# A change to a kernel

A Trainium2 kernel in Tile for eight cores. Each change is traced through the code before it is run; then its result is given, and at the end why.

## The inputs

From the reference program:

~~~python
D_MODEL = 2048
BATCH = 1
SEQ = 256
DEPTH = 1
CTX_LEN = 256
GRID_W = 64
MLA_HEADS = 8
QK_NOPE_DIM = 128
QK_ROPE_DIM = 64
V_HEAD_DIM = 128
Q_LORA_RANK = 512
KV_LORA_RANK = 256
MLA_WIDTH = MLA_HEADS * V_HEAD_DIM
ATTN_SCALE = (QK_NOPE_DIM + QK_ROPE_DIM) ** -0.5
ROPE_BASE = 10000.0
Q_BLOCK = 128
CONV_WIDTH = D_MODEL - MLA_WIDTH
CONV_K = 3
Q_END = Q_LORA_RANK
KV_END = Q_END + KV_LORA_RANK
KR_END = KV_END + QK_ROPE_DIM
IN_COLS = KR_END + 3 * CONV_WIDTH
N_EXPERTS = 32
N_EXPERT_GROUPS = 4
TOPK_GROUPS = 2
TOP_K = 4
EXPERT_FF = 256
SHARED_FF = 512
ROUTED_SCALE = 2.5
N_MOD = 6
NORM_EPS = 1e-6
kernel_name = "hybrid_mla_shortconv_moe_dit_block"
_drawn_inputs = setup_float32
def setup_float32(seed: int = 0) -> dict:
    key = jax.random.key(0)
    ks = jax.random.split(key, 26)
    f32 = jnp.float32
    def nrm(k, shape, s):
        return jax.random.normal(k, shape, f32) * s
    def gain(k, shape):
        return 1.0 + 0.02 * jax.random.normal(k, shape, f32)
    d = D_MODEL
    return {
        "x": nrm(ks[0], (BATCH, SEQ, d), 1.0),
        "c": nrm(ks[1], (BATCH, d), 1.0),
        "ctx": nrm(ks[2], (BATCH, CTX_LEN, d), 1.0),
        "c_ctx": nrm(ks[3], (d,), 1.0),
        "w_mod": nrm(ks[4], (DEPTH, d, N_MOD * d), 0.5 * d ** -0.5),
        "b_mod": nrm(ks[5], (DEPTH, N_MOD * d), 0.02),
        "attn_norm": gain(ks[6], (DEPTH, d)),
        "w_in": nrm(ks[7], (DEPTH, d, IN_COLS), d ** -0.5),
        "q_a_norm": gain(ks[8], (DEPTH, Q_LORA_RANK)),
        "w_q_b": nrm(ks[9], (DEPTH, Q_LORA_RANK, MLA_HEADS * (QK_NOPE_DIM + QK_ROPE_DIM)), Q_LORA_RANK ** -0.5),
        "kv_a_norm": gain(ks[10], (DEPTH, KV_LORA_RANK)),
        "w_kv_b": nrm(ks[11], (DEPTH, KV_LORA_RANK, MLA_HEADS * (QK_NOPE_DIM + V_HEAD_DIM)), KV_LORA_RANK ** -0.5),
        "conv_w": nrm(ks[12], (DEPTH, CONV_K, CONV_WIDTH), CONV_K ** -0.5),
        "o_norm_mla": gain(ks[13], (DEPTH, MLA_WIDTH)),
        "o_norm_conv": gain(ks[14], (DEPTH, CONV_WIDTH)),
        "w_out": nrm(ks[15], (DEPTH, d, d), d ** -0.5),
        "ffn_norm": gain(ks[16], (DEPTH, d)),
        "w_router": nrm(ks[17], (DEPTH, d, N_EXPERTS), d ** -0.5),
        "router_bias": nrm(ks[18], (DEPTH, N_EXPERTS), 0.01),
        "w_exp_gate": nrm(ks[19], (DEPTH, N_EXPERTS, d, EXPERT_FF), d ** -0.5),
        "w_exp_up": nrm(ks[20], (DEPTH, N_EXPERTS, d, EXPERT_FF), d ** -0.5),
        "w_exp_down": nrm(ks[21], (DEPTH, N_EXPERTS, EXPERT_FF, d), EXPERT_FF ** -0.5),
        "w_sh_gate": nrm(ks[22], (DEPTH, d, SHARED_FF), d ** -0.5),
        "w_sh_up": nrm(ks[23], (DEPTH, d, SHARED_FF), d ** -0.5),
        "w_sh_down": nrm(ks[24], (DEPTH, SHARED_FF, d), SHARED_FF ** -0.5),
        "final_norm": gain(ks[25], (d,)),
    }
def setup_float32(seed=0):
    import zlib
    import numpy as np
    out = dict(_drawn_inputs(seed))
    spreads = {}
    factors = {'attn_norm': 3.251,
     'q_a_norm': 7.341,
     'o_norm_mla': 3.425,
     'o_norm_conv': 3.056,
     'final_norm': 2.717}
    for name, (base, spread) in spreads.items():
        noise = np.random.default_rng([zlib.crc32(name.encode()), seed]).standard_normal(out[name].shape)
        drawn = base * np.exp(spread * noise) if base else spread * noise
        out[name] = __import__('jax').numpy.asarray(drawn.astype(out[name].dtype))
    for name, factor in factors.items():
        out[name] = (out[name] * factor).astype(out[name].dtype)
    return out
def setup_inputs():
    return {k: jnp.asarray(v).astype(jnp.bfloat16) for k, v in setup_float32(0).items()}
~~~

## The kernel

This version passes the check below. Parts that the changes do not touch are left out, as marked.

~~~python
import numpy as np
import ml_dtypes
from concourse import mybir
import concourse.bass as bass
CORES = ("core_a", "core_b", "hbm")
BF = mybir.dt.bfloat16
HF = mybir.dt.float16
F32 = mybir.dt.float32
ALU = mybir.AluOpType
AF = mybir.ActivationFunctionType
AX = mybir.AxisListType
GROUPS = [list(range(8))]
EPS = 1e-6
ATTN_SCALE = 192.0 ** -0.5
def input_shard_spec():
    return {
        "x": (None, None, CORES),
        "ctx": (None, None, CORES),
        "attn_norm": (None, CORES),
        "ffn_norm": (None, CORES),
        "o_norm_mla": (None, CORES),
        "o_norm_conv": (None, CORES),
# ... lines 23 to 34 left out
CAP = 128
def _const_bf16():
    i = np.arange(128)
    ident = np.eye(128)
    fold = (i[:, None] % 64 == i[None, :] % 64).astype(np.float64)
    blk = (i[:, None] // 8 == i[None, :] // 8).astype(np.float64)
    sel = (i[:, None] == i[None, :] % 8).astype(np.float64)
    ones = np.ones((128, 128))
    tri = (i[:, None] < i[None, :]).astype(np.float64)
    iota = np.broadcast_to(np.arange(CAP), (128, CAP))
    return np.concatenate([ident, fold, blk, sel, ones, tri, iota], axis=1).astype(ml_dtypes.bfloat16)
def _rope_table():
    t = np.arange(256)
    inv = 10000.0 ** (-np.arange(16) / 16.0)
    row = (t // 64)[None, :] * inv[:, None]
    col = (t % 64)[None, :] * inv[:, None]
    ang = np.concatenate([row, row, col, col], axis=0)
    out = np.zeros((128, 512), np.float16)
    out[0:64, 0:256] = 1.0
    out[0:64, 256:512] = np.cos(ang)
    out[64:128, 256:512] = np.sin(ang)
    return out
def kernel(tc, ins, outs):
    nc = tc.nc
    V, S, G, T = nc.vector, nc.scalar, nc.gpsimd, nc.tensor
    pid = nc.partition_id()
    cb_d = nc.inline_tensor(_const_bf16(), name="const_bf")
    cs_d = nc.inline_tensor(_rope_table(), name="const_rope")
    sync_dep = mybir.DependencyInfo(mybir.DependencyClass.Sync, mybir.DependencyReason.DATA)
    with (
        tc.sbuf_pool(name="sb", bufs=1) as sb,
        tc.sbuf_pool(name="wring", bufs=12) as wr_pool,
        tc.psum_pool(name="ps", bufs=8) as pp,
    ):
        def bank(name, dt=F32):
            return pp.tile([128, 512 if dt == F32 else 1024], dt, tag="bank", name=name)
        def wtile(name):
            return wr_pool.tile([128, 4096], BF, tag="W", name=name)
        def load(out, in_, after=None):
            i = nc.sync.dma_start(out=out, in_=in_)
            if after is not None:
                tc.add_manual_dep(i.ins, after.ins.name, sync_dep, reason="load order")
            return i
        sq8 = sb.tile([128, 8, 4], F32, name="sq8")
        mb = sb.tile([128, 5120], HF, name="mb")
        recvm = mb[:, 0:2560].rearrange("p (r f) -> p r f", r=8)
        fullm = mb[:, 2560:5120].rearrange("p (r f) -> p r f", r=8)
        nxa = sb.tile([128, 8, 512], HF, name="nxa")
        oca = sb.tile([128, 8, 130], F32, name="oca")
        oma = sb.tile([128, 8, 130], F32, name="oma")
        gf8 = sb.tile([8, 256], HF, name="gf8")
        rla = sb.tile([128, 8, 102], F32, name="rla")
        hz = sb.tile([128, 512], HF, name="hz")
        htk = sb.tile([128, 8, 512], HF, name="htk")
        h2t = mb[:, 0:4096].rearrange("p (k f) -> p k f", k=16)
        zrf = nxa[:].rearrange("p r f -> p (r f)")
        zr = [zrf[:, t * 2048 : t * 2048 + 2048].rearrange("p (r f) -> p r f", r=8) for t in range(2)]
        finf = mb[:, 0:4096].bitcast(BF)
        fin = [finf[:, t * 2048 : t * 2048 + 2048].rearrange("p (r f) -> p r f", r=8) for t in range(2)]
        shared = [
            sq8[:], recvm, fullm, nxa[:], oca[:], oma[:], gf8[:], rla[:], hz[:], htk[:],
            zr[0], zr[1], fin[0], fin[1],
        ]
        slot = dict(zip((0, 1, 2, 3, 4, 5, 7, 8, 9, 10, 12, 13, 14, 15), range(14)))
        cx = sb.tile([128, 4, 256], BF, name="cx")
        load(cx[:, 2:4, :], ins["x"][0].rearrange("(t p) d -> p t d", p=128))
        cb = sb.tile([128, 768 + CAP], BF, name="cb")
        S.dma_start(out=cx[:, 0:2, :], in_=ins["ctx"][0].rearrange("(t p) d -> p t d", p=128))
        cv = sb.tile([128, 2, 16], BF, name="cv")
        S.dma_start(out=cv[:, 0, :], in_=ins["c"][0].rearrange("(p k) -> p k", p=128))
        S.dma_start(out=cv[:, 1, :], in_=ins["c_ctx"][:].rearrange("(p k) -> p k", p=128))
        wm_view = ins["w_mod"][0].rearrange("(p k) (j c) -> j p k c", p=128, j=6)
        wmod = {}
        def load_mod(j, after=None):
            wmod[j] = wtile(f"wm{j}")
            load(
                wmod[j][:].rearrange("p (k c) -> p k c", k=16), wm_view[j][:, :, bass.ds(pid * 256, 256)], after
            )
        load_mod(1)
        S.dma_start(out=cb[:], in_=cb_d[:])
        vrow = sb.tile([14, 128], BF, name="vrow")
        vrow2 = sb.tile([13, 128], BF, name="vrow2")
# ... lines 117 to 129 left out
        ident, fold, blk = cb[:, 0:128], cb[:, 128:256], cb[:, 256:384]
        sel8, ones, tri = cb[0:8, 384:512], cb[:, 512:640], cb[:, 640:768]
        iota = cb[:, 768 : 768 + CAP]
        mhalf = sb.tile([128, 8], F32, name="mhalf")
        V.memset(mhalf[:], -0.5)
        onesh = sb.tile([128, 128], HF, name="onesh")
        V.memset(onesh[:], 1.0)
        def rpow(ap, n):
            G.tensor_tensor(ap, ap, mhalf[:, 0:n], ALU.pow)
        def mean_eps(out, in_, n):
            V.tensor_scalar(out, in_, 1.0 / n, EPS, ALU.mult, ALU.add)
        with tc.collective(replica_groups=GROUPS, shared_outs=shared, sems=14) as cc, tc.manual_schedule():
            sems = list(cc.sems)
            def exchange(i, dst, src, **kw):
                inc = cc.remote_dma_broadcast_einops(dst, src, remote_sem=sems[slot[i]], **kw)
                return lambda: cc.wait_inc(sems[slot[i]], inc, acquire=[shared[slot[i]]])
            warmw = sb.tile([128, 512], HF, name="warmw")
            G.memset(warmw[:], 0.0)
            def warm(n, name):
                b = bank(name)
                for _ in range(n):
                    T.matmul(b[:], lhsT=warmw[:, 0:128], rhs=warmw[:], start=True, stop=True)
            warm(17, "warm_a")
            ssq = sb.tile([128, 4], F32, name="ssq")
            junk = sb.tile([128, 256], F32, name="junk")
            junk2 = sb.tile([128, 256], F32, name="junk2")
# ... lines 156 to 161 left out
            wi = sb.tile([128, 2, 832], BF, name="wi", tag="x_wi")
            load(wi[:], ins["w_in"][0][bass.ds(pid * 256, 256), 0:832].rearrange("(j p) c -> p j c", p=128))
            cs = sb.tile([128, 512], HF, name="cs", tag="x_cs")
            wkv = sb.tile([128, 2, 256], BF, name="wkv", tag="x_wkv")
            load(wkv[:], ins["w_kv_b"][0].rearrange("(n p) c -> p n c", p=128))
            wq = sb.tile([128, 4, 192], BF, name="wq", tag="x_wq")
# ... lines 168 to 175 left out
            def load_conv(g, after=None):
                load(wic[g], wc_view[:, :, bass.ds(pid * 128 + (832 + 1024 * g), 128)], after)
# ... lines 178 to 180 left out
            th = sb.tile([128, 2, 16], F32, name="th")
            S.activation(th[:], cv[:], AF.Exp, scale=-1.0)
            V.tensor_scalar(th[:], th[:], 1.0, None, ALU.add)
            V.reciprocal(th[:], th[:])
            sc = sb.tile([128, 16, 2], HF, name="sc")
            V.tensor_tensor(sc[:].rearrange("p k v -> p v k"), th[:], cv[:], ALU.mult)
            identh = sb.tile([128, 128], HF, name="identh")
            V.tensor_copy(identh[:], ident)
            pv = bank("pv", BF)
            vc = sb.tile([128, 48], F32, name="vc")
            def mod_mm(js, nv, name):
                pm = bank(name)
                for a, j in enumerate(js):
                    wj = wmod[j][:].rearrange("p (k c) -> p k c", k=16)
                    for t in range(2):
                        o = pm[:, (a * 2 + t) * nv : (a * 2 + t) * nv + nv]
                        for k in range(16):
                            T.matmul(
                                o, lhsT=wj[:, k, t * 128 : t * 128 + 128], rhs=sc[:, k, 0:nv],
                                start=(k == 0), stop=(k == 15),
                            )
                return pm
            def mod_out(pm, js, nv, name):
                res = sb.tile([128, len(js), 2, nv], F32, name=name + "s")
                for a, j in enumerate(js):
                    for v in range(nv):
                        V.tensor_tensor(
                            res[:, a, :, v],
                            pm[:, a * 2 * nv : (a + 1) * 2 * nv].rearrange("p (t v) -> p t v", v=nv)[:, :, v],
                            vc[:, 2 * j : 2 * j + 2], ALU.add,
                        )
                return res
            def bcast_cols(dst, col, n):
                for t in range(n):
                    V.tensor_scalar(dst[:, t, :], identh[:], col[:, t : t + 1], None, ALU.mult)
            p1 = mod_mm([1], 2, "p1")
            T.transpose(pv[:, 0:14], vrow[:], cb[0:14, 0:14])
            wait0()
            rx = sb.tile([128, 4], F32, name="rx")
            V.tensor_reduce(rx[:], sq8[:].rearrange("p r t -> p t r"), AX.X, ALU.add)
            mean_eps(rx[:], rx[:], 2048.0)
            rpow(rx[:], 4)
            dgx = sb.tile([128, 4, 128], HF, name="dgx", tag="x_dgx")
            S.copy(vc[:, 0:14], pv[:, 0:14])
            bcast_cols(dgx, rx, 4)
            m1 = mod_out(p1, [1], 2, "m1")
            s1 = sb.tile([128, 2, 2], F32, name="s1")
            for v in range(2):
                V.scalar_tensor_tensor(s1[:, :, v], m1[:, 0, :, v], 1.0, vc[:, 12:14], ALU.add, ALU.mult)
            warm(6, "warm_b")
            pxn = [bank("pxn0"), bank("pxn1")]
            for j in range(2):
                for t in range(4):
                    T.matmul(
                        pxn[j][:, t * 128 : t * 128 + 128], lhsT=cx[:, t, j * 128 : j * 128 + 128], rhs=dgx[:, t, :],
                        start=True, stop=True,
                    )
            p0 = mod_mm([0], 2, "p0")
            warm(3, "warm_c")
            m0 = mod_out(p0, [0], 2, "m0")
            nx = sb.tile([128, 2, 2, 256], HF, name="nx", tag="x_nx")
            for v, g in ((1, 0), (0, 1)):
                V.tensor_scalar(
                    nx[:, g, 0, :], pxn[0][:, g * 256 : g * 256 + 256],
                    s1[:, 0, v : v + 1], m0[:, 0, 0, v : v + 1], ALU.mult, ALU.add,
                )
                S.activation(
# ... lines 248 to 250 left out
            wkr = sb.tile([128, 2, 128], BF, name="wkr")
            def with_rot(dst, src):
                G.tensor_copy(dst[:, :, 0:64], src)
                d4 = dst[:, :, 64:128].rearrange("p n (b h f) -> p n b h f", b=2, h=2)
                s4 = src.rearrange("p n (b h f) -> p n b h f", b=2, h=2)
                for b in range(2):
                    G.tensor_scalar(d4[:, :, b, 0, :], s4[:, :, b, 1, :], -1.0, None, ALU.mult)
                    G.tensor_copy(d4[:, :, b, 1, :], s4[:, :, b, 0, :])
            with_rot(wkr[:], wi[:, :, 768:832])
            pm = sb.tile([128, 2560], HF, name="pm", tag="tD")
            last = None
            for n in (0, 1, 2):
                b = bank(f"pkv{n}")
                for j in range(2):
                    w = wi[:, j, 512 + n * 128 : 640 + n * 128] if n < 2 else wkr[:, j, :]
                    T.matmul(b[:], lhsT=w, rhs=nx[:, :, j, :], start=(j == 0), stop=(j == 1))
                if n != 1:
                    S.copy(pm[:, n * 512 : n * 512 + 512], b[:])
                else:
                    V.tensor_copy(pm[:, n * 512 : n * 512 + 512], b[:])
            for n2 in range(2):
                b = bank(f"pq{n2}")
                for h in range(2):
                    n = n2 * 2 + h
                    for j in range(2):
# ... lines 276 to 278 left out
                        )
                (V.tensor_copy if n2 else S.copy)(pm[:, 1536 + n2 * 512 : 2048 + n2 * 512], b[:])
            wait1 = exchange(1, recvm, pm[:], rearrange="R p (S f) -> S p R f")
            wait3 = exchange(3, nxa[:], nx[:, 1].rearrange("p j f -> p (j f)"), repeat="R p f -> S p R f")
            pv2 = bank("pv2", BF)
            T.transpose(pv2[:, 0:13], vrow2[:], cb[0:13, 0:13])
            V.tensor_copy(vc[:, 14:27], pv2[:, 0:13])
            wqs = sb.tile([128, 4, 192], HF, name="wqs", tag="x_wqs")
            for n in range(4):
                V.tensor_scalar(wqs[:, n, :], wq[:, n, :], vc[:, 16 + n : 17 + n], None, ALU.mult)
            wqr = sb.tile([128, 4, 128], HF, name="wqr", tag="x_wqr")
            with_rot(wqr[:], wqs[:, :, 128:192])
            dgc = sb.tile([128, 3, 128], HF, name="dgc")
            bcast_cols(dgc, vc[:, 24:27], 3)
            wkvs = sb.tile([128, 2, 256], HF, name="wkvs", tag="x_wkvs")
            for n in range(2):
                V.tensor_scalar(wkvs[:, n, :], wkv[:, n, :], vc[:, 20 + n : 21 + n], None, ALU.mult)
            warm(8, "warm_d")
            wait1()
            bm = bank("bm")
            for r in range(8):
                T.matmul(bm[:, 0:320], lhsT=identh[:], rhs=recvm[:, r, :], start=(r == 0), stop=(r == 7))
            redm = sb.tile([128, 320], HF, name="redm")
            rd = V.tensor_copy(redm[:], bm[:, 0:320])
            wait2 = exchange(2, fullm, redm[:], repeat="R p f -> S p R f")
            load_conv(0, rd)
            wo = wtile("wo")
            wo3 = wo[:].rearrange("p (n c) -> p n c", n=16)
            load(wo3, ins["w_out"][0].rearrange("(n p) c -> p n c", p=128), rd)
            load_mod(2, rd)
            wsh = wtile("wsh")
            wsg = wsh[:, 0:2048].rearrange("p (n c) -> p n c", n=16)
            wsd = wsh[0:64, 2048:4096]
            load(wsg[:, :, 0:64], ins["w_sh_gate"][0].rearrange("(n p) e -> p n e", p=128))
            warm(6, "warm_e")
            wait3()
            conv_bank = {}
            def conv_mm(g):
                conv_bank[g] = bank(f"cv{g}")
                for k in range(16):
                    T.matmul(
                        conv_bank[g][:, 0:256], lhsT=wic[g][:, k, :], rhs=nxa[:, k // 2, (k % 2) * 256 : (k % 2) * 256 + 256],
                        start=(k == 0), stop=(k == 15),
                    )
            conv_mm(1)
            gc = sb.tile([128, 256], F32, name="gc", tag="x_dgx")
            wait2()
            fm = fullm.rearrange("p r f -> p (r f)")
            fq = fm[:, 1536:2560]
            fsq = sb.tile([128, 2560], BF, name="fsq", tag="tD")
            V.tensor_tensor(fsq[:, 0:512], fm[:, 0:512], fm[:, 0:512], ALU.mult)
            S.activation(fsq[:, 512:1024], fm[:, 512:1024], AF.Square)
            V.tensor_tensor(fsq[:, 1536:2048], fm[:, 1536:2048], fm[:, 1536:2048], ALU.mult)
            S.activation(fsq[:, 2048:2560], fm[:, 2048:2560], AF.Square)
            tk = sb.tile([128, 512], HF, name="tk", tag="x_tk")
# ... lines 334 to 341 left out
            for t in range(4):
                for n in range(2):
                    T.matmul(
                        bss[:, t : t + 1], lhsT=fsq[:, n * 512 + t * 128 : n * 512 + t * 128 + 128],
                        rhs=ones[:, 0:1], start=(n == 0), stop=(n == 1),
                    )
            for t in range(2):
                for n in range(4):
                    T.matmul(
                        bss[:, 4 + t : 5 + t], lhsT=fsq[:, 1536 + n * 256 + t * 128 : 1664 + n * 256 + t * 128],
                        rhs=ones[:, 0:1], start=(n == 0), stop=(n == 3),
                    )
            rk = sb.tile([128, 6], F32, name="rk")
# ... lines 355 to 361 left out
            rkb = sb.tile([128, 512], F32, name="rkb", tag="x_rkb")
            S.copy(rkb[:], bk[:])
            qn = sb.tile([128, 256], HF, name="qn")
            S.copy(qn[:], bq[:, 0:256])
            bkr = bank("bkr")
            T.matmul(bkr[:], lhsT=fold, rhs=tk[:], start=True, stop=True)
            kr = sb.tile([128, 512], HF, name="kr", tag="x_kr")
            S.copy(kr[:], bkr[:])
            qr = sb.tile([128, 256], HF, name="qr")
            V.tensor_tensor(qr[:], bq[:, 256:512], cs[:, 256:512], ALU.mult)
            dgk = sb.tile([128, 4, 128], HF, name="dgk", tag="x_dgk")
            bcast_cols(dgk, rk, 4)
            brk = bank("brk")
            T.matmul(brk[:], lhsT=onesh[:], rhs=dgk[:].rearrange("p t f -> p (t f)"), start=True, stop=True)
            kn = sb.tile([128, 512], HF, name="kn", tag="x_kn")
            V.tensor_tensor(kn[:], brk[:], rkb[:], ALU.mult)
            rqs = sb.tile([128, 2], F32, name="rqs")
# ... lines 379 to 387 left out
            for h in range(2):
                b = bank(f"bs{h}")
                T.matmul(b[:], lhsT=qr[:, h * 128 : h * 128 + 128], rhs=kr[:], start=True, stop=False)
                T.matmul(b[:], lhsT=qn[:, h * 128 : h * 128 + 128], rhs=kn[:], start=False, stop=True)
                bs.append(b)
            conv_mm(2)
            conv_mm(0)
            pe, sm = [], []
            for h in range(2):
                m = sb.tile([128, 1], F32, name=f"mx{h}")
                V.tensor_reduce(m[:], bs[h][:], AX.X, ALU.max)
                V.tensor_scalar(m[:], m[:], rqs[:, h : h + 1], -1.0, ALU.mult, ALU.mult)
                p_ = sb.tile([128, 512], HF, name=f"pe{h}")
                s_ = sb.tile([128, 1], F32, name=f"sm{h}")
# ... lines 402 to 404 left out
            vv = sb.tile([128, 4, 128], HF, name="vv", tag="x_vv")
            for t in range(4):
                V.tensor_scalar(vv[:, t, :], bv[:, t * 128 : t * 128 + 128], rk[:, t : t + 1], None, ALU.mult)
            u = sb.tile([128, 258], HF, name="u", tag="x_wkvs")
            V.memset(u[:], 0.0)
            V.tensor_tensor(u[:, 1:257], conv_bank[2][:, 0:256], gc[:], ALU.mult)
            pts = sb.tile([128, 2, 4, 128], HF, name="pts", tag="x_pts")
            bo = bank("bo")
            for h in range(2):
                V.reciprocal(sm[h][:], sm[h][:])
                d_ = sb.tile([128, 128], HF, name=f"dgs{h}")
                V.tensor_scalar(d_[:], identh[:], sm[h][:], None, ALU.mult)
                pt = bank(f"pt{h}")
                for k in range(4):
                    T.matmul(
                        pt[:, k * 128 : k * 128 + 128], lhsT=pe[h][:, k * 128 : k * 128 + 128], rhs=d_[:],
                        start=True, stop=True,
                    )
                if h == 0:
                    V.tensor_copy(pts[:, h].rearrange("p k q -> p (k q)"), pt[:])
                else:
                    S.copy(pts[:, h].rearrange("p k q -> p (k q)"), pt[:])
                for k in range(4):
                    T.matmul(
# ... lines 429 to 431 left out
            def send_heads(i, dst, src, gain, name, sc_):
                pay = sb.tile([128, 130], F32, name=name)
                sq = sb.tile([128, 256], BF, name=name + "q")
                S.activation(sq[:], src, AF.Square, scale=sc_)
                V.tensor_scalar(pay[:, 0:128].bitcast(HF), src, gain, sc_, ALU.mult, ALU.mult)
                b = bank(name + "b")
                for t in range(2):
                    T.matmul(b[:, t : t + 1], lhsT=sq[:, t * 128 : t * 128 + 128], rhs=ones[:, 0:1], start=True, stop=True)
                last = V.tensor_copy(pay[:, 128:130], b[:, 0:2])
                return exchange(i, dst, pay[:], repeat="R p f -> S p R f"), last
            wait5, pay5 = send_heads(5, oma[:], bo[:, 0:256], vc[:, 22:23], "om", 1.0)
            by = bank("by")
            for k in range(3):
                T.matmul(by[:, 0:256], lhsT=dgc[:, k, :], rhs=u[:, k : k + 256], start=(k == 0), stop=(k == 2))
            gb = sb.tile([128, 256], F32, name="gb", tag="x_kr")
            S.copy(gb[:], conv_bank[0][:, 0:256])
            y = sb.tile([128, 256], F32, name="y", tag="x_wqr")
            V.tensor_tensor(y[:], by[:, 0:256], gb[:], ALU.mult)
            wait4, pay4 = send_heads(4, oca[:], y[:], vc[:, 23:24], "oc", 1.0)
            load_mod(4, pay4)
            wrt = sb.tile([128, 2, 32], BF, name="wrt")
            load(wrt[:], ins["w_router"][0].rearrange("(n p) e -> p n e", p=128), pay4)
            load_mod(3, pay4)
            load_mod(5)
            m2 = mod_out(mod_mm([2], 1, "p2"), [2], 1, "m2")
            gac = sb.tile([128, 2, 128], HF, name="gac")
            for t in range(2):
                V.tensor_copy(gac[:, t, :], m2[:, 0, t, 0:1].to_broadcast([128, 128]))
            pga = bank("pga")
            for t in range(2):
                T.matmul(pga[:, t * 128 : t * 128 + 128], lhsT=gac[:, t, :], rhs=identh[:], start=True, stop=True)
            gab = sb.tile([128, 256], F32, name="gab", tag="x_wkv")
            S.copy(gab[:], pga[:, 0:256])
            warm(8, "warm_f")
            def head_rstd(a, n, name):
                o = sb.tile([128, 2], F32, name=name)
                V.tensor_reduce(o[:], a[:, :, 128:130].rearrange("p r t -> p t r"), AX.X, ALU.add)
                mean_eps(o[:], o[:], n)
                rpow(o[:], 2)
                return o
            def out_mm(a, lo, name):
                b = bank(name)
                for t in range(2):
                    for r in range(8):
                        T.matmul(
                            b[:, t * 256 : t * 256 + 256],
                            lhsT=a[:, r, 0:128].bitcast(HF)[:, t * 128 : t * 128 + 128], rhs=wo3[:, lo + r, :],
                            start=(r == 0), stop=(r == 7),
                        )
                return b
# ... lines 482 to 485 left out
            hx = sb.tile([128, 2, 256], F32, name="hx", tag="x_wi")
            for t in range(2):
                S.activation(hx[:, t, :], bB[:, t * 256 : t * 256 + 256], AF.Copy, scale=rc[:, t : t + 1])
            wait5()
            bA = out_mm(oma, 0, "bA")
            rm = head_rstd(oma, 1024.0, "rm")
            p4 = mod_mm([4], 1, "p4")
            hb = sb.tile([128, 2, 256], HF, name="hb", tag="x_vv")
            pay8 = sb.tile([128, 102], F32, name="pay8")
            m4 = mod_out(p4, [4], 1, "m4")
            V.scalar_tensor_tensor(pay8[:, 66:68], m4[:, 0, :, 0], 1.0, vc[:, 14:16], ALU.add, ALU.mult)
            p3 = mod_mm([3], 1, "p3")
            for t in range(2):
                V.scalar_tensor_tensor(
                    hx[:, t, :], bA[:, t * 256 : t * 256 + 256], rm[:, t : t + 1], hx[:, t, :], ALU.mult, ALU.add
                )
                V.tensor_tensor(hx[:, t, :], hx[:, t, :], gab[:], ALU.mult)
                V.tensor_tensor(hb[:, t, :], hx[:, t, :], cx[:, 2 + t, :], ALU.add)
                S.activation(junk2[:], hb[:, t, :], AF.Square, accum_out=pay8[:, 64 + t : 65 + t])
            m3 = mod_out(p3, [3], 1, "m3")
            V.tensor_copy(pay8[:, 68:70], m3[:, 0, :, 0])
            sfc = sb.tile([128, 2, 128], HF, name="sfc")
# ... lines 508 to 511 left out
            for t in range(2):
                for j in range(2):
                    T.matmul(
                        pht[:, j * 256 + t * 128 : j * 256 + t * 128 + 128], lhsT=hb[:, t, j * 128 : j * 128 + 128],
                        rhs=identh[:], start=True, stop=True,
                    )
            hst = sb.tile([128, 2, 256], HF, name="hst", tag="x_dgk")
# ... lines 519 to 532 left out
            wait8 = exchange(8, rla[:], pay8[:], repeat="R p f -> S p R f")
            wait10 = exchange(10, htk[:], hb[:].rearrange("p t f -> p (t f)"), repeat="R p f -> S p R f")
            wait9 = exchange(9, hz[:], hb[:].rearrange("p t f -> p (t f)"), rearrange="R (S a) f -> S (a R) f")
            fn8 = sb.tile([8, 256], BF, name="fn8")
            S.dma_start(out=fn8[:], in_=ins["final_norm"][:].rearrange("(q f) -> q f", q=8))
            rb1 = sb.tile([1, 32], BF, name="rb1")
            S.dma_start(out=rb1[:], in_=ins["router_bias"][:])
            weg, weu, wed = {}, {}, {}
            def load_expert(e, kinds):
                for d, key, n in kinds:
                    a = wtile(f"{key}{e}")
                    d[e] = a[:].rearrange("p (n c) -> p n c", n=n)
                    load(d[e], ins[key][0, e].rearrange("(n p) c -> p n c", p=128))
            gu_w = ((weg, "w_exp_gate", 16), (weu, "w_exp_up", 16))
            dn_w = ((wed, "w_exp_down", 2),)
            load(wsg[:, :, 64:128], ins["w_sh_up"][0].rearrange("(n p) e -> p n e", p=128), pl8)
            load(wsd, ins["w_sh_down"][0])
            load_expert(0, gu_w)
            for e in range(1, 4):
# ... lines 552 to 555 left out
            prb = bank("prb")
            T.matmul(prb[:, 0:32], lhsT=cb[0:1, 512:640], rhs=rb1[:], start=True, stop=True)
            wait8()
            rl = sb.tile([128, 66], F32, name="rl")
            V.tensor_reduce(rl[:], rla[:, :, 0:66].rearrange("p r c -> p c r"), AX.X, ALU.add)
            rt = sb.tile([128, 2], F32, name="rt")
            mean_eps(rt[:], rl[:, 64:66], 2048.0)
            rpow(rt[:], 2)
            dgr = sb.tile([128, 2, 128], HF, name="dgr")
            bias = sb.tile([128, 32], F32, name="bias")
            V.tensor_reduce(bias[:], rla[:, :, 70:102].rearrange("p r c -> p c r"), AX.X, ALU.add)
            bcast_cols(dgr, rt, 2)
            sg = sb.tile([128, 2, 32], F32, name="sg")
            for t in range(2):
                V.scalar_tensor_tensor(
                    sg[:, t, :], rl[:, t * 32 : t * 32 + 32], rt[:, t : t + 1], bias[:], ALU.mult, ALU.add
                )
            S.activation(sg[:], sg[:], AF.Tanh, scale=0.5)
            V.tensor_scalar(sg[:], sg[:], 0.5, 0.5, ALU.mult, ALU.add)
            se = sb.tile([128, 2, 32], F32, name="se")
            for t in range(2):
                V.tensor_tensor(se[:, t, :], sg[:, t, :], prb[:, 0:32], ALU.add)
            m8 = sb.tile([128, 8, 8], F32, name="m8")
            for t in range(2):
                for g in range(4):
                    V.max(m8[:, t * 4 + g, :], se[:, t, g * 8 : g * 8 + 8])
            gs = sb.tile([128, 2, 8], F32, name="gs")
            V.memset(gs[:], -1e30)
            V.tensor_tensor(
                gs[:, :, 0:4], m8[:, :, 0].rearrange("p (t g) -> p t g", t=2),
                m8[:, :, 1].rearrange("p (t g) -> p t g", t=2), ALU.add,
            )
            g8 = sb.tile([128, 2, 8], F32, name="g8")
            k8 = sb.tile([128, 2, 8], F32, name="k8")
            gm = sb.tile([128, 2, 4], F32, name="gm")
            cm = sb.tile([128, 2, 32], F32, name="cm")
            wsum = sb.tile([128, 2], F32, name="wsum")
# ... lines 593 to 595 left out
            V.tensor_tensor(
                se[:].rearrange("p t (g e) -> p (t g) e", g=4), se[:].rearrange("p t (g e) -> p (t g) e", g=4),
                gm[:].rearrange("p t g -> p (t g)").unsqueeze(2).to_broadcast([128, 8, 8]), ALU.add,
            )
            for t in range(2):
# ... lines 601 to 605 left out
            own = sb.tile([128, 2, 4], F32, name="own")
            V.tensor_copy(own[:], cm[:, :, bass.ds(pid * 4, 4)])
            any_ = sb.tile([128, 2], F32, name="any")
            V.tensor_reduce(any_[:], own[:], AX.X, ALU.max)
            msk = sb.tile([128, 2], HF, name="msk")
            V.tensor_scalar(msk[:], any_[:], 0.0, None, ALU.is_gt)
            mskf = sb.tile([128, 2], F32, name="mskf")
            V.tensor_scalar(mskf[:], any_[:], 0.0, None, ALU.is_gt)
            s2f = sb.tile([128, 16], F32, name="s2f")
            sff = sb.tile([128, 16], F32, name="sff")
            S.copy(s2f[:].rearrange("p (r j) -> p r j", r=8), rla[:, :, 66:68])
            S.copy(sff[:].rearrange("p (r j) -> p r j", r=8), rla[:, :, 68:70])
            wait10()
            for k in range(16):
                b = bank(f"h2{k}")
                for t in range(2):
                    lo = t * 256 + (k % 2) * 128
                    T.matmul(
                        b[:, t * 128 : t * 128 + 128], lhsT=htk[:, k // 2, lo : lo + 128], rhs=dgr[:, t, :],
                        start=True, stop=True,
                    )
                S.activation(h2t[:, k, :], b[:, 0:256], AF.Identity, scale=s2f[:, k : k + 1], bias=sff[:, k : k + 1])
            pps = bank("pps")
            T.matmul(pps[:, 0:1], lhsT=tri, rhs=msk[:, 0:1], start=True, stop=True)
            T.matmul(pps[:, 1:2], lhsT=tri, rhs=msk[:, 1:2], start=True, stop=False)
            T.matmul(pps[:, 1:2], lhsT=ones, rhs=msk[:, 0:1], start=False, stop=True)
            mr = sb.tile([128, 2], F32, name="mr")
            V.tensor_tensor(mr[:], msk[:], rt[:], ALU.mult)
            pos = sb.tile([128, 2], F32, name="pos")
            V.tensor_copy(pos[:], pps[:, 0:2])
            pg = sb.tile([128, 2, CAP], HF, name="pg", tag="x_wq")
            for t in range(2):
                V.tensor_scalar(pg[:, t, :], iota, pos[:, t : t + 1], mr[:, t : t + 1], ALU.is_equal, ALU.mult)
            hg = sb.tile([128, 16, CAP], HF, name="hg")
            def gather(dst, sel):
                for k in range(16):
                    b = bank(f"hg{k}")
                    for t in range(2):
                        lo = t * 256 + (k % 2) * 128
                        T.matmul(
                            b[:, 0:CAP], lhsT=htk[:, k // 2, lo : lo + 128], rhs=sel[:, t, :],
                            start=(t == 0), stop=(t == 1),
                        )
                    V.tensor_scalar(
                        dst[:, k, :], b[:, 0:CAP], s2f[:, k : k + 1], sff[:, k : k + 1], ALU.mult, ALU.add
                    )
            gather(hg, pg)
            V.reciprocal(wsum[:], wsum[:])
            ocw = sb.tile([128, 2, 4], HF, name="ocw")
            for t in range(2):
                V.tensor_scalar(ocw[:, t, :], own[:, t, :], wsum[:, t : t + 1], 1.25, ALU.mult, ALU.mult)
            pc = sb.tile([128, 2, CAP], HF, name="pc", tag="x_wqs")
            for t in range(2):
                V.tensor_scalar(pc[:, t, :], iota, pos[:, t : t + 1], mskf[:, t : t + 1], ALU.is_equal, ALU.mult)
            cw = sb.tile([128, 4], F32, name="cw")
            p2 = sb.tile([CAP, 256], HF, name="p2")
            at = sb.tile([128, 4, 2, CAP], HF, name="at", tag="tD")
            sha = sb.tile([64, 256], HF, name="sha")
            ae = {}
            def gate_up(e, src):
                b = bank(f"gu{e}")
                for k in range(16):
                    T.matmul(b[:, 0:256], lhsT=src[:, k, :], rhs=weg[e][:, k, :], start=(k == 0), stop=(k == 15))
                for k in range(16):
                    T.matmul(b[:, 256:512], lhsT=src[:, k, :], rhs=weu[e][:, k, :], start=(k == 0), stop=(k == 15))
                return b
            def act_fn(e, b, w):
                tg = sb.tile([CAP, 256], F32, tag="tg", bufs=2, name=f"tg{e}")
                a = sb.tile([CAP, 256], HF, tag="ae", bufs=2, name=f"ae{e}")
                S.activation(tg[:], b[:, 0:256], AF.Tanh, scale=0.5)
                V.scalar_tensor_tensor(tg[:], tg[:], 1.0, b[:, 0:256], ALU.add, ALU.mult)
                V.scalar_tensor_tensor(a[:], tg[:], w[:, e : e + 1], b[:, 256:512], ALU.mult, ALU.mult)
                ae[e] = a
            def act_t(e, dst):
                b = bank(f"at{e}", HF)
                for f in range(2):
                    T.transpose(b[:, f * CAP : f * CAP + CAP], ae[e][:, f * 128 : f * 128 + 128], identh[:])
                S.copy(dst[:, e].rearrange("p f c -> p (f c)"), b[:, 0 : 2 * CAP])
            def down(e, yb, src):
                for c in range(4):
                    if e == 0:
                        yb[c] = bank(f"ys{c}")
                    for f in range(2):
                        T.matmul(
                            yb[c][:], lhsT=src[:, e, f, :], rhs=wed[e][:, f, c * 512 : c * 512 + 512],
                            start=(e == 0 and f == 0), stop=(e == 3 and f == 1),
                        )
            def slot_prep(sel, cw_, p2_):
                b = bank("cwb")
                for t in range(2):
                    T.matmul(b[:, 0:4], lhsT=sel[:, t, :], rhs=ocw[:, t, :], start=(t == 0), stop=(t == 1))
                V.tensor_copy(cw_[:], b[:, 0:4])
                b = bank("p2b", HF)
                for t in range(2):
                    T.transpose(b[:, t * 128 : t * 128 + 128], sel[:, t, :], identh[:])
                S.copy(p2_[:], b[:, 0:256])
            g0 = gate_up(0, hg)
            slot_prep(pc, cw, p2)
            act_fn(0, g0, cw)
            bsh = bank("bsh")
            for g in range(2):
                for k in range(16):
                    T.matmul(
                        bsh[0:64, g * 256 : g * 256 + 256], lhsT=wsg[:, k, g * 64 : g * 64 + 64],
                        rhs=h2t[:, k, :], start=(k == 0), stop=(k == 15),
                    )
            shs = sb.tile([64, 256], F32, name="shs", tag="x_kn")
            S.activation(shs[:], bsh[0:64, 0:256], AF.Tanh, scale=0.5)
            V.scalar_tensor_tensor(shs[:], shs[:], 1.0, bsh[0:64, 0:256], ALU.add, ALU.mult)
            V.scalar_tensor_tensor(sha[:], shs[:], 0.5, bsh[0:64, 256:512], ALU.mult, ALU.mult)
            m5 = mod_out(mod_mm([5], 1, "p5"), [5], 1, "m5")
            gfb = sb.tile([128, 2], HF, name="gfb")
            V.tensor_copy(gfb[:], m5[:, 0, :, 0])
            pgf = bank("pgf")
            for t in range(2):
                T.matmul(pgf[0:1, t * 128 : t * 128 + 128], lhsT=gfb[:, t : t + 1], rhs=identh[:], start=True, stop=True)
            gf1 = sb.tile([1, 256], HF, name="gf1")
            V.tensor_copy(gf1[:], pgf[0:1, 0:256])
            wait7 = exchange(7, gf8[:], gf1[:], repeat="R p f -> S (R p) f")
            ysb = {}
            act_t(0, at)
            for e in range(1, 4):
                g0 = gate_up(e, hg)
                act_fn(e, g0, cw)
                down(e - 1, ysb, at)
                act_t(e, at)
            gfl = sb.tile([128, 512], F32, name="gfl", tag="x_pts")
            wait7()
            wait9()
            pgl = bank("pgl")
            T.matmul(pgl[:, 0:256], lhsT=sel8, rhs=gf8[:], start=True, stop=True)
            T.matmul(pgl[:, 256:512], lhsT=sel8, rhs=fn8[:], start=True, stop=True)
            V.tensor_copy(gfl[:], pgl[:])
            yb = {}
            def shared_part(t, c):
                yb[t, c] = bank(f"y{t}{c}")
                T.matmul(
                    yb[t, c][:], lhsT=sha[:, t * 128 : t * 128 + 128], rhs=wsd[:, c * 512 : c * 512 + 512],
                    start=True, stop=False,
                )
            for c in range(4):
                shared_part(0, c)
            down(3, ysb, at)
            ys = sb.tile([CAP, 2048], HF, name="ys")
            for c in range(4):
                (V.tensor_copy if c % 2 else S.copy)(ys[:, c * 512 : c * 512 + 512], ysb[c][:])
            yy = sb.tile([128, 2, 8, 256], HF, name="yy")
            wait12 = []
            blkf = sb.tile([128, 128], F32, name="blkf")
            V.tensor_copy(blkf[:], blk)
            z = sb.tile([128, 2, 256], F32, name="z", tag="x_nx")
            fsum = sb.tile([128, 2], F32, name="fsum")
            rf = sb.tile([128, 2], F32, name="rf")
            fo = sb.tile([128, 2, 256], BF, name="fo", tag="x_tk")
            def combine(t):
                for c in range(4):
                    if t:
                        shared_part(t, c)
                    T.matmul(
                        yb[t, c][:], lhsT=p2[:, t * 128 : t * 128 + 128], rhs=ys[:, c * 512 : c * 512 + 512],
                        start=False, stop=True,
                    )
            def send(t):
                for c in range(4):
                    (V.tensor_copy if c % 2 else S.copy)(
                        yy[:, t, 2 * c : 2 * c + 2, :].rearrange("p q f -> p (q f)"), yb[t, c][:]
                    )
                wait12.append(exchange(12 + t, zr[t], yy[:, t], rearrange="R (S a) q f -> S (a q) R f"))
            wfin = []
            def finish(t):
                wait12[t]()
                bz = bank(f"bz{t}")
                for r in range(8):
                    T.matmul(bz[:, 0:256], lhsT=identh[:], rhs=zr[t][:, r, :], start=(r == 0), stop=(r == 7))
                V.tensor_tensor(z[:, t, :], bz[:, 0:256], gfl[:, 0:256], ALU.mult)
                V.tensor_tensor(z[:, t, :], z[:, t, :], hz[:, t * 256 : t * 256 + 256], ALU.add)
                S.activation(junk2[:], z[:, t, :], AF.Square, accum_out=fsum[:, t : t + 1])
                bn = bank(f"bn{t}")
                T.matmul(bn[:, 0:1], lhsT=blkf[:], rhs=fsum[:, t : t + 1], start=True, stop=True)
                mean_eps(rf[:, t : t + 1], bn[:, 0:1], 2048.0)
                rpow(rf[:, t : t + 1], 1)
                V.scalar_tensor_tensor(fo[:, t, :], z[:, t, :], rf[:, t : t + 1], gfl[:, 256:512], ALU.mult, ALU.mult)
                wfin.append(exchange(14 + t, fin[t], fo[:, t, :], repeat="R p f -> S p R f"))
            for t in range(2):
                combine(t)
                send(t)
            finish(0)
            finish(1)
            for t in range(2):
                wfin[t]()
                (nc.sync, S)[t].dma_start(
                    out=outs[0][0, t * 128 : t * 128 + 128, :].rearrange("(s a) (q f) -> (a q) s f", a=16, q=8),
                    in_=fin[t],
                )
~~~

## The check

Each version is built for the chip and then run in the instruction-level simulator with its race detector on. The run must end, and the outputs must be finite and agree with the reference within bounds. A version can fail by a data race, a semaphore race, a deadlock, NaN or inf, wrong values, a read of memory that it has not written, or a refusal by the build. The simulator fills memory that was never written with NaN and refuses most reads of bytes that still belong to an earlier tile. Tile gives a tile its slot at its first write; tiles of one tag take their slots in the order in which the code first writes them, while other ready work may be reordered; a deadlock over slots is found when the kernel is built. The race detector takes semaphore waits and drains, with what follows from them, as order. Queue order serves between TensorE's matmuls and transposes, except in the row-tile case below; on another engine it does not order a compute instruction's write after an earlier compute instruction's read, whatever the distance. It also counts as data races, when nothing orders them, two engines on one PSUM bank and 32-partition quadrant, reads included; two matmuls from different row tiles of one tiling mode into one bank and quadrant; and two Pool instructions in which different Q7 cores both read or both write the same 16 partitions, the cores being counted from each operand's start partition. A wait on an engine's compute instruction covers its earlier compute instructions. Most reads of SBUF or PSUM bytes last written under another tensor's name are refused, padding included.

## Change 1, to the kernel above

~~~diff
--- before.py
+++ after.py
@@ -308,7 +308,7 @@
             load_mod(2, rd)
             wsh = wtile("wsh")
             wsg = wsh[:, 0:2048].rearrange("p (n c) -> p n c", n=16)
-            wsd = wsh[0:64, 2048:4096]
+            wsd = oma[0:64].rearrange("p r f -> p (r f)")[:, 0:1024].bitcast(BF)
             load(wsg[:, :, 0:64], ins["w_sh_gate"][0].rearrange("(n p) e -> p n e", p=128))
             warm(6, "warm_e")
             wait3()
@@ -629,13 +629,20 @@
             T.matmul(pps[:, 0:1], lhsT=tri, rhs=msk[:, 0:1], start=True, stop=True)
             T.matmul(pps[:, 1:2], lhsT=tri, rhs=msk[:, 1:2], start=True, stop=False)
             T.matmul(pps[:, 1:2], lhsT=ones, rhs=msk[:, 0:1], start=False, stop=True)
+            T.matmul(pps[0:1, 2:3], lhsT=ones[:, 0:1], rhs=msk[:, 0:1], start=True, stop=False)
+            T.matmul(pps[0:1, 2:3], lhsT=ones[:, 0:1], rhs=msk[:, 1:2], start=False, stop=True)
+            cnt = sb.tile([1, 1], mybir.dt.int32, name="cnt")
+            V.tensor_copy(cnt[:], pps[0:1, 2:3])
             mr = sb.tile([128, 2], F32, name="mr")
             V.tensor_tensor(mr[:], msk[:], rt[:], ALU.mult)
             pos = sb.tile([128, 2], F32, name="pos")
             V.tensor_copy(pos[:], pps[:, 0:2])
             pg = sb.tile([128, 2, CAP], HF, name="pg", tag="x_wq")
-            for t in range(2):
-                V.tensor_scalar(pg[:, t, :], iota, pos[:, t : t + 1], mr[:, t : t + 1], ALU.is_equal, ALU.mult)
+            pc = sb.tile([128, 2, CAP], HF, name="pc", tag="x_wqs")
+            def one_hot(dst, w):
+                for t in range(2):
+                    V.tensor_scalar(dst[:, t, :], iota, pos[:, t : t + 1], w[:, t : t + 1], ALU.is_equal, ALU.mult)
+            one_hot(pg, mr)
             hg = sb.tile([128, 16, CAP], HF, name="hg")
             def gather(dst, sel):
                 for k in range(16):
@@ -654,9 +661,7 @@
             ocw = sb.tile([128, 2, 4], HF, name="ocw")
             for t in range(2):
                 V.tensor_scalar(ocw[:, t, :], own[:, t, :], wsum[:, t : t + 1], 1.25, ALU.mult, ALU.mult)
-            pc = sb.tile([128, 2, CAP], HF, name="pc", tag="x_wqs")
-            for t in range(2):
-                V.tensor_scalar(pc[:, t, :], iota, pos[:, t : t + 1], mskf[:, t : t + 1], ALU.is_equal, ALU.mult)
+            one_hot(pc, mskf)
             cw = sb.tile([128, 4], F32, name="cw")
             p2 = sb.tile([CAP, 256], HF, name="p2")
             at = sb.tile([128, 4, 2, CAP], HF, name="at", tag="tD")
@@ -681,26 +686,28 @@
                 for f in range(2):
                     T.transpose(b[:, f * CAP : f * CAP + CAP], ae[e][:, f * 128 : f * 128 + 128], identh[:])
                 S.copy(dst[:, e].rearrange("p f c -> p (f c)"), b[:, 0 : 2 * CAP])
+            def down_c(e, b, c, src):
+                for f in range(2):
+                    T.matmul(
+                        b[:], lhsT=src[:, e, f, :], rhs=wed[e][:, f, c * 512 : c * 512 + 512],
+                        start=(e == 0 and f == 0), stop=(e == 3 and f == 1),
+                    )
             def down(e, yb, src):
                 for c in range(4):
                     if e == 0:
                         yb[c] = bank(f"ys{c}")
-                    for f in range(2):
-                        T.matmul(
-                            yb[c][:], lhsT=src[:, e, f, :], rhs=wed[e][:, f, c * 512 : c * 512 + 512],
-                            start=(e == 0 and f == 0), stop=(e == 3 and f == 1),
-                        )
+                    down_c(e, yb[c], c, src)
             def slot_prep(sel, cw_, p2_):
                 b = bank("cwb")
                 for t in range(2):
                     T.matmul(b[:, 0:4], lhsT=sel[:, t, :], rhs=ocw[:, t, :], start=(t == 0), stop=(t == 1))
-                V.tensor_copy(cw_[:], b[:, 0:4])
+                V.tensor_copy(cw_, b[:, 0:4])
                 b = bank("p2b", HF)
                 for t in range(2):
                     T.transpose(b[:, t * 128 : t * 128 + 128], sel[:, t, :], identh[:])
-                S.copy(p2_[:], b[:, 0:256])
+                S.copy(p2_, b[:, 0:256])
             g0 = gate_up(0, hg)
-            slot_prep(pc, cw, p2)
+            slot_prep(pc, cw[:], p2[:])
             act_fn(0, g0, cw)
             bsh = bank("bsh")
             for g in range(2):
@@ -759,8 +766,6 @@
             fo = sb.tile([128, 2, 256], BF, name="fo", tag="x_tk")
             def combine(t):
                 for c in range(4):
-                    if t:
-                        shared_part(t, c)
                     T.matmul(
                         yb[t, c][:], lhsT=p2[:, t * 128 : t * 128 + 128], rhs=ys[:, c * 512 : c * 512 + 512],
                         start=False, stop=True,
@@ -786,9 +791,41 @@
                 rpow(rf[:, t : t + 1], 1)
                 V.scalar_tensor_tensor(fo[:, t, :], z[:, t, :], rf[:, t : t + 1], gfl[:, 256:512], ALU.mult, ALU.mult)
                 wfin.append(exchange(14 + t, fin[t], fo[:, t, :], repeat="R p f -> S p R f"))
-            for t in range(2):
-                combine(t)
-                send(t)
+            crowd = nc.values_load(
+                cnt[0:1, 0:1], engines=(mybir.EngineType.PE, mybir.EngineType.Activation, mybir.EngineType.DVE),
+                skip_runtime_bounds_check_because="only compared with a constant, never an address",
+            )
+            ys2 = htk[:, 0:4, :].rearrange("p r f -> p (r f)")
+            p2b = htk[:, 4, 0:256]
+            def scatter_rest(t):
+                for c in range(4):
+                    T.matmul(
+                        yb[t, c][:], lhsT=p2b[:, t * 128 : t * 128 + 128], rhs=ys2[:, c * 512 : c * 512 + 512],
+                        start=False, stop=False,
+                    )
+            with tc.If(crowd > CAP):
+                V.tensor_scalar(pos[:], pos[:], -float(CAP), None, ALU.add)
+                one_hot(pg, mr)
+                one_hot(pc, mskf)
+                gather(hg, pg)
+                slot_prep(pc, cw[:], p2b)
+                for e in range(4):
+                    act_fn(e, gate_up(e, hg), cw)
+                    act_t(e, at)
+                for c in range(4):
+                    b = bank(f"yr{c}")
+                    for e in range(4):
+                        down_c(e, b, c, at)
+                    (V.tensor_copy if c % 2 else S.copy)(ys2[:, c * 512 : c * 512 + 512], b[:])
+                scatter_rest(0)
+            combine(0)
+            send(0)
+            for c in range(4):
+                shared_part(1, c)
+            with tc.If(crowd > CAP):
+                scatter_rest(1)
+            combine(1)
+            send(1)
             finish(0)
             finish(1)
             for t in range(2):
~~~

### Trace

1. Hunks in diff order.
 - `wsd` becomes a BF view of `oma[0:64]` instead of the upper half of `wsh` (W ring).
 - Two M=1 matmuls into `pps[0:1, 2:3]`, and a new tile `cnt` of [1,1] int32.
 - `one_hot` replaces two loops. The `pc` tile call (tag x_wqs) moves up; its first write stays put.
 - `down_c` is split out of `down`; `slot_prep` takes APs.
 - `shared_part(1, c)` leaves `combine` and becomes a loop of its own after `send(0)`.
 - `values_load` of `cnt`, two `tc.If` blocks, and `ys2`, `p2b` as views of `htk`. No semaphore of the exchange is added.

2. Shape of `wsd`. `oma` is [128, 8, 130] F32, so a row has 1040 words. `[:, 0:1024].bitcast(BF)` gives 2048 BF elements in 4096 of 4160 bytes, on partitions 0 to 63. That matches `wsh[0:64, 2048:4096]`, and `c * 512 : c * 512 + 512` with c = 3 ends at 2048. `sha` has 64 partitions, so K = 64 on both sides. The shape holds.

3. Can the load of `wsd` hit `oma` while it is still wanted? Writers are the eight senders of exchange 5; `wait5()` stands before `bA = out_mm(oma, 0, "bA")` and acquires `shared[slot[5]]`, which is `oma`. Readers are those matmuls and `head_rstd(oma, ...)` on Vector. `load(wsd, ins["w_sh_down"][0])` comes after both in the code, and the view belongs to the tile `oma`, so the write-after-read is tracked on that tile and the DMA waits for PE and Vector. No later exchange names `oma`. Later reads by `shared_part` are under the name `oma`, the name the DMA wrote. The sharding of w_sh_down is not printed (input_shard_spec is partly left out), but the [64, 2048] size is unchanged. Closed.

4. The W ring has 12 slots, and the If body now reads `weg[e]`, `weu[e]` and `wed[e]` for e = 0 to 3 again. Do twelve expert tiles kept alive to the end deadlock? The expert loads number 4 × 3 = 12. Other W tiles alive when they start are `wsh` and `wm5`; `wm4` and `wm3` are read in `p4` and `p3`, earlier on PE, and `wo` in `out_mm`. So ten expert tiles find slots and two wait for `wsh` and `wm5`. `wsh` is now read last by the `bsh` matmuls, since `wsd` no longer lives there; `wm5` is read last by `mod_mm([5], ...)`. Both stand after `gate_up(0, hg)` and before `gate_up(1, hg)`. `gate_up(0)` needs weg0 and weu0, issued first by `load_expert(0, gu_w)`. The order of the others is left out, but neither `bsh` nor `p5` needs any of them. Had `wsd` stayed in `wsh`, thirteen tiles would be alive together; the first hunk is what breaks that cycle. If slots were given in rotation, expert 8 would follow `wsh` and expert 11 `wm5`, with the same result. No cycle.

5. The count. `msk` is 0 or 1 in HF and `ones` is BF, a pair already used by `lhsT=ones, rhs=msk[:, 0:1]`. The third group opens with `start=True` in the bank of columns 0 and 1. By the Trainium skill's PSUM page this clears written-bits over the whole bank in the quadrant but leaves data, and both earlier groups had finished adding. The second matmul finds the bit of column 2 set and adds. `V.tensor_copy(cnt[:], pps[0:1, 2:3])` reads fp32 from PSUM and writes int32 in SBUF; values up to 256 are exact. `pos` is copied from it by the same engine after that, so no second engine reads the bank. Correct.

6. `pc`. First write is `one_hot(pc, mskf)`, where the old loop stood, after `wqs` is dead. `mskf`, `mr` and `pos` are all written before. `one_hot(pg, mr)` gives the same instructions as before. `pg` and `pc` now live into the If; no later tile printed uses tags x_wq or x_wqs.

7. PSUM slots at the tail. `shared_part(0, c)` takes four, `down(3, ysb, at)` still holds ys0 to ys3: eight. The four copies into `ys` free four. In the If: `hg0`, `hg1`, ... each hold one until Vector has read it, then `cwb`, `p2b`, `gu0`, `at0`, ..., `yr0` to `yr3`; four slots rotate and none waits on a later tile. After it, `combine(0)` and `send(0)` end yb[0,·], while `shared_part(1, 0..3)` needs four slots, which the ys banks left. `bz0` and `bn0` follow the copies. It fits in eight.

8. Accumulation in yb. Bank y0c: `start=True, stop=False` from `shared_part`, optionally `start=False, stop=False` from `scatter_rest`, then `start=False, stop=True`. No other `start` reaches that bank in between, the If body using others. The same holds for y1c. With the If skipped, the sums are the former ones.

9. Is the If body right if taken? `pos` drops by 128, so tokens 128 and up match `iota` 0 to 127 and the first 128 match nothing. `gather` reads `htk` before anything overwrites it: `S.copy(p2_, ...)` into `htk[:, 4, 0:256]` needs the PE transposes, issued after the gather matmuls, and matmuls end in program order as the Trainium skill's TensorE page states. `ys2` spans `htk[:, 0:4, :]`, 2048 elements, written c = 0 to 3 after that. `at`, `cw`, `hg` are overwritten after their first use: `down(3)` precedes and `ys` is already copied. `p2` is preserved for `combine`.

10. Does `scatter_rest(1)` read bytes never written? Both blocks test `crowd > CAP` on the same loaded value, so the second is entered only if the first wrote `ys2` and `p2b`. `htk` was filled by exchange 10 anyway, behind `wait10()`.

11. Engines inside the If: T, V and S only; no G, no DMA, no exchange. `values_load` names PE, Activation and DVE, which cover them. `cnt` is written once, long before. Are the skipped semaphore increments made good? Tile produces all semaphores and schedules an If as a discrete unit. Whether it accepts an If under `tc.manual_schedule()` is not shown, so no refusal can be read from the lines. Repeated names such as `hg0` and `tg0` are likewise a builder matter.

12. Can a peer's writes meet the new local ones? Exchange 14 fills `mb` on this core only after the peer passed `wait12[t]`, which includes this core's `send(t)`, after `bsh` has read `h2t`. Exchange 12 fills `nxa`. The If writes only `htk` among shared buffers, and no exchange after 10 targets it.

13. Weighing: no step reached a failure. The riskiest new access is the DMA of `wsd` into `oma`, closed by `wait5()` with the tracked readers `out_mm(oma, ...)` and `head_rstd(oma, ...)`. The ring of twelve comes next, closed by `wsh` ending at `bsh`. What remains open is builder behaviour around the conditional. The forecast is that the version passes.

Verdict before the run: it passes the check (chance of passing: 75 in 100).

### Result

The version passed the check.

## Why change 1 passed

A near version deadlocked:

~~~text
concourse.bass_interp.DeadlockException: Deadlock detected!
Tile w_exp_down3_858 (needed by I-859, InstDMACopy from kernel.py::74) is waiting for a slot of tag 'W' of pool 'wring' (bufs=12); all of that tag's slots are held by w_exp_down0_844, w_exp_down1_850, w_exp_down2_856, w_exp_gate0_836, w_exp_gate1_840, w_exp_gate2_846, w_exp_gate3_852, w_exp_up0_838, w_exp_up1_842, w_exp_up2_848, w_exp_up3_854, wsh_394.
If the tiles on a line above must be live at the same time, raise bufs= for their tag or give some of them another tag.
Core 0, ins I-1389, InstMatmult from kernel.py::691 deadlocked waiting for instruction I-859, InstDMACopy from kernel.py::74 to complete in instruction I-1389
[cut]
~~~

From that version to this one:

~~~diff
--- before.py
+++ after.py
@@ -309,5 +309,5 @@
             wsh = wtile("wsh")
             wsg = wsh[:, 0:2048].rearrange("p (n c) -> p n c", n=16)
-            wsd = wsh[0:64, 2048:4096]
+            wsd = oma[0:64].rearrange("p r f -> p (r f)")[:, 0:1024].bitcast(BF)
             load(wsg[:, :, 0:64], ins["w_sh_gate"][0].rearrange("(n p) e -> p n e", p=128))
             warm(6, "warm_e")
~~~

The change reads every expert weight again inside `with tc.If(crowd > CAP):`, through `gate_up(e, hg)` and `down_c(e, b, c, at)`. So all twelve expert tiles of tag W must stay live together until that block, and `wr_pool` has `bufs=12`.

The place to break is a thirteenth W tile with an equally late reader. In the near version `wsd = wsh[0:64, 2048:4096]`, so `shared_part` keeps `wsh` alive until after the If. Its message lists eleven expert tiles plus `wsh_394` as holders and `w_exp_down3_858` waiting. The matmul I-1389 waits for that tile's load: by the hunk headers line 691 is the `T.matmul(` of `down_c`, and its first call with `wed[3]` is in `down(3, ysb, at)`. `wsh` cannot be released before `shared_part(1, c)`, which lies beyond.

The line that prevents this is `wsd = oma[0:64].rearrange("p r f -> p (r f)")[:, 0:1024].bitcast(BF)`. With it the last reader of `wsh` is the `bsh` group, ahead of `gate_up(1, hg)`, so the slot frees in time. `oma` is free by then: `wait5()`, `out_mm(oma, 0, "bA")` and `head_rstd(oma, 1024.0, "rm")` all precede `load(wsd, ...)`. The rule, that a slot is held until its tile's last access, comes from the message and Tile's releases.

On a chip. No chip run of this version is shown, and a pass in the simulator leaves that open.

The trace in hindsight. The forecast was right. Step 4 decided it: it counted 4 × 3 = 12 expert tiles, named thirteen live tiles as the cycle that a `wsd` left in `wsh` would bring, and the near run shows just that. Its order of the other loads rested on left-out lines, as it said; the sharding in step 3 likewise.

Step 12 is incomplete where it names only exchanges 14 and 12: `finish` sends both 14 and 15 into `mb`, through `fin[0]` and `fin[1]`, and `send` sends both 12 and 13 into `nxa`, through `zr[0]` and `zr[1]`. Exchanges 14 and 15 still follow the peer's `wait12[t]()`, and the If touches neither buffer, so its conclusion stands. Step 9 is loose in "tokens 128 and up": `pos` is a rank among the tokens routed to this core, not a token number, and tokens that are not routed are zeroed by `mr` and `mskf`.

The pass settles the doubts of step 11: the builder accepts `tc.If` under `tc.manual_schedule()` and the repeated tile names. Whether the If body ran on any core is not shown.

To carry over. When a change adds late readers to tiles of a ring, count every tile of that tag live at the new last read against `bufs`. A small tenant that shares a slot counts as a whole slot until its own last read.
